# Per-head mean-square reduction of the recurrent branch moved to split F32R matmuls, with new staging buffers and handoffs

A Trainium2 kernel in raw Bass, reviewed for correctness before it was run.

## The reference

~~~python
import jax, jax.numpy as jnp
from jax import lax
import numpy as np
D_MODEL = 1024
BATCH = 1
SEQ = 256
DEPTH = 2
DEC_BATCH = 8
DEC_SEQ = 1
PAST_LEN = 1024
PAGE_SIZE = 128
HEAD_DIM = 64
DSWA_GROUPS = ((128, 1), (512, 4), (2048, 16))
HEADS_PER_GROUP = 2
A_HEADS = HEADS_PER_GROUP * len(DSWA_GROUPS)
A_WIDTH = A_HEADS * HEAD_DIM
A_OUT = HEADS_PER_GROUP * HEAD_DIM
CONV_WIDTH = 384
CONV_K = 3
C_HEADS = 4
C_DK = 64
C_DV = 64
C_WIDTH = C_HEADS * C_DK
CHUNK = 64
N_BRANCH = 3
D_FF = 4 * D_MODEL
ROPE_THETA = 10000.0
EPS = 1e-6
NEG_BIG = -1e30
LB_FLOOR = 1e-30
IN_COLS = 3 * A_WIDTH + 3 * CONV_WIDTH + 4 * C_WIDTH + N_BRANCH * D_MODEL
kernel_name = 'hybrid_dilated_conv_hgrn2_step'
def rmsnorm(x, g):
    xf = x.astype(jnp.float32)
    y = xf * lax.rsqrt(jnp.mean(xf * xf, axis=-1, keepdims=True) + EPS)
    return (y * g.astype(jnp.float32)).astype(x.dtype)
def split_in(z):
    sizes = [A_WIDTH] * 3 + [CONV_WIDTH] * 3 + [C_WIDTH] * 4 + [N_BRANCH * D_MODEL]
    idx, acc = [], 0
    for s in sizes[:-1]:
        acc += s
        idx.append(acc)
    return jnp.split(z, idx, axis=-1)
def rope(x, pos):
    half = HEAD_DIM // 2
    inv = ROPE_THETA ** (-jnp.arange(half, dtype=jnp.float32) / half)
    ang = pos.astype(jnp.float32)[:, None] * inv[None, :]
    cos = jnp.cos(ang)[None, :, None, :]
    sin = jnp.sin(ang)[None, :, None, :]
    xf = x.astype(jnp.float32)
    x1, x2 = xf[..., :half], xf[..., half:]
    return jnp.concatenate([x1 * cos - x2 * sin, x2 * cos + x1 * sin], axis=-1).astype(x.dtype)
def masked_softmax(s, valid):
    s = jnp.where(valid, s.astype(jnp.float32) * (HEAD_DIM ** -0.5), NEG_BIG)
    lse = jax.nn.logsumexp(s, axis=-1, keepdims=True)
    return jnp.exp(s - lse), lse[..., 0]
def dilated_band_attn(q, k, v, window, dil):
    bsz, T, H, dh = q.shape
    band = window // dil
    n = T // dil
    nb = -(-n // band)
    n_pad = nb * band
    def by_residue(t, front):
        t = t.reshape(bsz, n, dil, H, dh).transpose(0, 2, 1, 3, 4)
        return jnp.pad(t, ((0, 0), (0, 0), (front, n_pad - n), (0, 0), (0, 0)))
    qb = by_residue(q, 0).reshape(bsz, dil, nb, band, H, dh)
    kb = by_residue(k, band).reshape(bsz, dil, nb + 1, band, H, dh)
    vb = by_residue(v, band).reshape(bsz, dil, nb + 1, band, H, dh)
    kk = jnp.concatenate([kb[:, :, :-1], kb[:, :, 1:]], axis=3)
    vv = jnp.concatenate([vb[:, :, :-1], vb[:, :, 1:]], axis=3)
    s = jnp.einsum('brnqhd,brnkhd->brnhqk', qb, kk)
    qi = jnp.arange(band)[:, None]
    kj = jnp.arange(2 * band)[None, :]
    dist = qi + band - kj
    key_idx = jnp.arange(nb)[:, None, None] * band + kj[None] - band
    valid = (dist >= 0) & (dist <= band) & (key_idx >= 0)
    p, lse = masked_softmax(s, valid[None, None, :, None])
    o = jnp.einsum('brnhqk,brnkhd->brnqhd', p.astype(v.dtype), vv)
    o = o.reshape(bsz, dil, n_pad, H, dh)[:, :, :n].transpose(0, 2, 1, 3, 4).reshape(bsz, T, H, dh)
    lse = lse.transpose(0, 1, 2, 4, 3).reshape(bsz, dil, n_pad, H)[:, :, :n]
    lse = lse.transpose(0, 2, 1, 3).reshape(bsz, T, H)
    return o, lse
def dilated_gather_attn(q, kv_ext, window, dil, pos):
    T = q.shape[1]
    band = window // dil
    steps = jnp.arange(band + 1)
    idx = window + jnp.arange(T)[:, None] - dil * steps[None, :]
    key_pos = pos[:, None] - dil * steps[None, :]
    kv = kv_ext[:, idx]
    s = jnp.einsum('bthd,btkhd->bhtk', q, kv[:, :, :, 0])
    p, lse = masked_softmax(s, (key_pos >= 0)[None, None])
    o = jnp.einsum('bhtk,btkhd->bthd', p.astype(kv.dtype), kv[:, :, :, 1])
    return o, lse.transpose(0, 2, 1)
def hgrn2_chunked(q, log_f, k, v, s0):
    bsz, T, H, dk = q.shape
    dv = v.shape[-1]
    nc = -(-T // CHUNK)
    tp = nc * CHUNK
    def chunks(t):
        t = jnp.pad(t.astype(jnp.float32), ((0, 0), (0, tp - T), (0, 0), (0, 0)))
        return t.reshape(bsz, nc, CHUNK, H, t.shape[-1]).transpose(1, 0, 3, 2, 4)
    qc, bc, kc, vc = chunks(q), jnp.cumsum(chunks(log_f), axis=3), chunks(k), chunks(v)
    causal = jnp.tril(jnp.ones((CHUNK, CHUNK), dtype=bool))
    def step(S, inp):
        qi, bi, ki, vi = inp
        diff = bi[:, :, :, None, :] - bi[:, :, None, :, :]
        decay = jnp.exp(jnp.where(causal[:, :, None], diff, NEG_BIG))
        att = jnp.einsum('bhtc,bhsc,bhtsc->bhts', qi, ki, decay)
        o = jnp.einsum('bhts,bhsv->bhtv', att, vi) + jnp.einsum('bhtc,bhcv->bhtv', qi * jnp.exp(bi), S)
        bl = bi[:, :, -1:, :]
        S = jnp.exp(bl)[:, :, 0, :, None] * S + jnp.einsum('bhsc,bhsv->bhcv', ki * jnp.exp(bl - bi), vi)
        return S, o
    s_fin, o = lax.scan(step, s0.astype(jnp.float32), (qc, bc, kc, vc))
    o = o.transpose(1, 0, 3, 2, 4).reshape(bsz, tp, H, dv)[:, :T]
    return o, s_fin
def trunk_layer(x, pos, kv_prev, conv_prev, hgrn_prev, gather,
                w_in, b_gate, norm1, conv_w, lower, hgrn_norm, w_pa, w_pb, w_pc, w_o, norm2, w_up, w_down):
    bsz, T, _ = x.shape
    h = rmsnorm(x, norm1)
    qa, ka, va, hb, gate_b, gate_c, qc, fc, ic, og, zg = split_in(h @ w_in)
    qa = rope(qa.reshape(bsz, T, A_HEADS, HEAD_DIM), pos)
    ka = rope(ka.reshape(bsz, T, A_HEADS, HEAD_DIM), pos)
    va = va.reshape(bsz, T, A_HEADS, HEAD_DIM)
    outs, lses, new_kv = [], [], []
    for gi, (win, dil) in enumerate(DSWA_GROUPS):
        sl = slice(gi * HEADS_PER_GROUP, (gi + 1) * HEADS_PER_GROUP)
        kv_new = jnp.stack([ka[:, :, sl], va[:, :, sl]], axis=2)
        kv_ext = jnp.concatenate([kv_prev[gi], kv_new], axis=1)
        if gather:
            o_g, lse_g = dilated_gather_attn(qa[:, :, sl], kv_ext, win, dil, pos)
        else:
            o_g, lse_g = dilated_band_attn(qa[:, :, sl], ka[:, :, sl], va[:, :, sl], win, dil)
        outs.append(o_g.astype(jnp.float32))
        lses.append(lse_g)
        new_kv.append(kv_ext[:, -win:])
    wts = jax.nn.softmax(jnp.stack(lses, axis=0), axis=0)
    ya = jnp.sum(wts[..., None] * jnp.stack(outs, axis=0), axis=0)
    ya = ya.reshape(bsz, T, A_OUT).astype(x.dtype)
    u = gate_c * hb
    u_ext = jnp.concatenate([conv_prev, u], axis=1)
    conv = sum(conv_w[j] * u_ext[:, j:j + T] for j in range(CONV_K))
    yb = gate_b * conv
    new_conv = u_ext[:, -(CONV_K - 1):]
    zf = fc.astype(jnp.float32).reshape(bsz, T, C_HEADS, C_DK)
    lb = lower.reshape(C_HEADS, C_DK)
    log_f = jnp.logaddexp(jnp.log(jnp.maximum(lb, LB_FLOOR)), jnp.log1p(-lb) + jax.nn.log_sigmoid(zf))
    kgate = (1.0 - lb) * jax.nn.sigmoid(-zf)
    oc, s_fin = hgrn2_chunked(qc.reshape(bsz, T, C_HEADS, C_DK), log_f, kgate,
                              ic.reshape(bsz, T, C_HEADS, C_DV), hgrn_prev)
    oc = oc * lax.rsqrt(jnp.mean(oc * oc, axis=-1, keepdims=True) + EPS)
    oc = oc * hgrn_norm.astype(jnp.float32).reshape(C_HEADS, C_DV)
    oc = oc * jax.nn.silu(og.astype(jnp.float32).reshape(bsz, T, C_HEADS, C_DV))
    yc = oc.reshape(bsz, T, C_WIDTH).astype(x.dtype)
    g = jax.nn.sigmoid((zg + b_gate).astype(jnp.float32)).reshape(bsz, T, N_BRANCH, D_MODEL)
    mix = g[:, :, 0] * (ya @ w_pa) + g[:, :, 1] * (yb @ w_pb) + g[:, :, 2] * (yc @ w_pc)
    x = x + mix.astype(x.dtype) @ w_o
    h2 = rmsnorm(x, norm2)
    x = x + jnp.square(jax.nn.relu(h2 @ w_up)) @ w_down
    return x, (new_kv[0], new_kv[1], new_kv[2], new_conv, s_fin.astype(x.dtype))
def setup_inputs(seed: int = 0) -> dict:
    key = jax.random.key(seed)
    ks = jax.random.split(key, 24)
    d = D_MODEL
    def nrm(k, shape, scale=1.0):
        return jax.random.normal(k, shape, jnp.float32) * scale
    def kv_shape(win):
        return (DEPTH, DEC_BATCH, win, 2, HEADS_PER_GROUP, HEAD_DIM)
    return {
        'x_prompt': nrm(ks[0], (BATCH, SEQ, d)),
        'x_sample': nrm(ks[1], (DEC_BATCH, DEC_SEQ, d)),
        'cache_kv_w128': nrm(ks[2], kv_shape(DSWA_GROUPS[0][0])),
        'cache_kv_w512': nrm(ks[3], kv_shape(DSWA_GROUPS[1][0])),
        'cache_kv_w2048': nrm(ks[4], kv_shape(DSWA_GROUPS[2][0])),
        'state_conv': nrm(ks[5], (DEPTH, DEC_BATCH, CONV_K - 1, CONV_WIDTH)),
        'state_hgrn': nrm(ks[6], (DEPTH, DEC_BATCH, C_HEADS, C_DK, C_DV), 0.3),
        'w_in': nrm(ks[7], (DEPTH, d, IN_COLS), d ** -0.5),
        'b_gate': nrm(ks[8], (DEPTH, N_BRANCH * d), 0.1),
        'norm1': 1.0 + nrm(ks[9], (DEPTH, d), 0.05),
        'conv_w': nrm(ks[10], (DEPTH, CONV_K, CONV_WIDTH), CONV_K ** -0.5),
        'hgrn_lb': nrm(ks[11], (DEPTH, C_WIDTH), 0.5),
        'hgrn_norm': 1.0 + nrm(ks[12], (DEPTH, C_WIDTH), 0.05),
        'w_pa': nrm(ks[13], (DEPTH, A_OUT, d), A_OUT ** -0.5),
        'w_pb': nrm(ks[14], (DEPTH, CONV_WIDTH, d), CONV_WIDTH ** -0.5),
        'w_pc': nrm(ks[15], (DEPTH, C_WIDTH, d), C_WIDTH ** -0.5),
        'w_o': nrm(ks[16], (DEPTH, d, d), d ** -0.5),
        'norm2': 1.0 + nrm(ks[17], (DEPTH, d), 0.05),
        'w_up': nrm(ks[18], (DEPTH, d, D_FF), d ** -0.5),
        'w_down': nrm(ks[19], (DEPTH, D_FF, d), D_FF ** -0.5),
        'norm_f': 1.0 + nrm(ks[20], (d,), 0.05),
    }
def reference(x_prompt, x_sample, cache_kv_w128, cache_kv_w512, cache_kv_w2048, state_conv, state_hgrn,
              w_in, b_gate, norm1, conv_w, hgrn_lb, hgrn_norm, w_pa, w_pb, w_pc, w_o, norm2, w_up, w_down,
              norm_f):
    sm = jax.nn.softmax(hgrn_lb.astype(jnp.float32), axis=0)
    lower = jnp.cumsum(sm, axis=0) - sm[0:1]
    bp, tp = x_prompt.shape[:2]
    bs, ts = x_sample.shape[:2]
    pos_p = jnp.arange(tp, dtype=jnp.int32)
    pos_s = PAST_LEN + jnp.arange(ts, dtype=jnp.int32)
    caches = (cache_kv_w128, cache_kv_w512, cache_kv_w2048)
    xp, xs = x_prompt, x_sample
    new_p = [[] for _ in range(5)]
    new_s = [[] for _ in range(5)]
    for l in range(DEPTH):
        params = (w_in[l], b_gate[l], norm1[l], conv_w[l], lower[l], hgrn_norm[l], w_pa[l], w_pb[l],
                  w_pc[l], w_o[l], norm2[l], w_up[l], w_down[l])
        zero_kv = [jnp.zeros((bp, win, 2, HEADS_PER_GROUP, HEAD_DIM), xp.dtype) for win, _ in DSWA_GROUPS]
        xp, st_p = trunk_layer(xp, pos_p, zero_kv, jnp.zeros((bp, CONV_K - 1, CONV_WIDTH), xp.dtype),
                               jnp.zeros((bp, C_HEADS, C_DK, C_DV), xp.dtype), False, *params)
        xs, st_s = trunk_layer(xs, pos_s, [c[l] for c in caches], state_conv[l], state_hgrn[l], True, *params)
        for i in range(5):
            new_p[i].append(st_p[i])
            new_s[i].append(st_s[i])
    y_prompt = rmsnorm(xp, norm_f)
    y_sample = rmsnorm(xs, norm_f)
    kvp128, kvp512, kvp2048, conv_p, hgrn_p = [jnp.stack(s, axis=0) for s in new_p]
    kvs128, kvs512, kvs2048, conv_s, hgrn_s = [jnp.stack(s, axis=0) for s in new_s]
    return (y_prompt, y_sample, kvp128, kvp512, kvp2048, conv_p, hgrn_p, kvs128, kvs512, kvs2048, conv_s, hgrn_s)
_drawn_inputs = setup_inputs
def setup_inputs(seed=0):
    import zlib
    import numpy as np
    out = dict(_drawn_inputs(seed))
    spreads = {}
    factors = {'hgrn_norm': 2.861}
    for name, (base, spread) in spreads.items():
        noise = np.random.default_rng([zlib.crc32(name.encode()), seed]).standard_normal(out[name].shape)
        drawn = base * np.exp(spread * noise) if base else spread * noise
        out[name] = __import__('jax').numpy.asarray(drawn.astype(out[name].dtype))
    for name, factor in factors.items():
        out[name] = (out[name] * factor).astype(out[name].dtype)
    return out
~~~

## The kernel before

This version passed the check below.

Parts that the change does not touch are left out, as marked.

~~~python
from contextlib import ExitStack
import numpy as np
import concourse.bass as bass
from concourse import mybir
F32 = mybir.dt.float32
F32R = mybir.dt.float32r
U32 = mybir.dt.uint32
ALU = mybir.AluOpType
ACT = mybir.ActivationFunctionType
AX_X = mybir.AxisListType.X
P = 128
D_MODEL, DEPTH, PROMPT, SAMPLES, PAST = 1024, 2, 256, 8, 1024
TOK = PROMPT + SAMPLES
KT = D_MODEL // P
HD = 64
HALF = P // 2
GROUPS = ((128, 1), (512, 4), (2048, 16))
NG = len(GROUPS)
BAND = 128
ROW_BLOCKS = 3
CLASSES = 4
ROW_KEYS = ROW_BLOCKS * P
D_FF = 4 * D_MODEL
FT = D_FF // P
EPS = 1e-6
LB_FLOOR = 1e-30
NEG = -1e30
SCALE = HD ** -0.5
ROW = 2 * 2 * HD
CT_Q, CT_K, CT_V, CT_HB, CT_GB, CT_GC, CT_CQ, CT_CF, CT_CI, CT_CO, CT_GATE = 0, 3, 6, 9, 12, 15, 18, 20, 22, 24, 26
N_GATE = 24
PAIR_ORDER = [10, 9, 11, 12, 0, 1, 2, 3, 4, 5, 6, 7, 8] + list(range(13, 25))
CT_OF_OUT = [2 * c + h for c in PAIR_ORDER for h in range(2)]
OUT_OF_CT = {ct: o for o, ct in enumerate(CT_OF_OUT)}
BRANCHES, BRANCH_GATE = ((1, 3), (4, 2), (0, 1)), (1, 2, 0)
BT = 6
U_IN, U_O, U_UP, U_DN, UNITS = 0, 58, 66, 98, 130
ALONE = 42
UNIT_KINDS = [("in", o) for o in range(ALONE)]
for _i in range(KT // 2):
    UNIT_KINDS += [("in", ALONE + 2 * _i), ("in", ALONE + 2 * _i + 1), ("br", 2 * _i), ("br", 2 * _i + 1)]
UNIT_OF = {kind: u for u, kind in enumerate(UNIT_KINDS)}
O_IN, O_O, O_UP, O_DN, OUTS = 0, 50, 58, 90, 98
RING = 4
LINE = 8
PAIRS = UNITS // 2
LEVELS = [1, 2, 4, 8, 16, 32, 64, 128]
L_LAST, L_FOLD = 0, 2 * HALF
FOLD_AT = {i: L_FOLD + 4 * sum(HALF // LEVELS[j - 1] for j in range(2, i)) for i in range(2, 9)}
L_COLS = FOLD_AT[8]
LV_SLOTS = 4
VALUE_PARTS = range(0, 4), range(4, 6)
LEVELS_AT = ((10, (2, 3)), (12, (4, 5)), (14, (6,)), (17, (7, 8)))
TURNS = (
# ... lines 55 to 68 left out
TURN = {name: i for i, name in enumerate(TURNS)}
BANK_TURNS = [len(TURNS[b::4]) for b in range(4)]
OTHER_SIGNAL = {f"branch {m} 2" for m in range(KT)}
READY_TURNS = [sum(name not in OTHER_SIGNAL for name in TURNS[b::4]) for b in range(4)]
READY_INDEX = {name: sum(t not in OTHER_SIGNAL for t in TURNS[i % 4:i + 1:4]) for name, i in TURN.items()}
DVE_STEPS, ACT_STEPS, POOL_STEPS = 22, 1, 71
ZW = 256
C_G1, C_G2, C_BG, C_CW, C_HN, C_LB, C_OM, NPAR = 0, 8, 16, 40, 49, 51, 53, 55
K_ONE, K_ID, K_REV, K_BLK, K_COS, K_SIN, K_DIAG, K_HSEL, K_OWN, K_SEL = 0, 128, 256, 384, 512, 776, 1040, 1064, 1192, 1196
NCONST = 1064 + 128 + 36
# ... lines 79 to 82 left out
def trunk(nc, io):
    with ExitStack() as ctx:
        def sb(name, shape, dt=F32, stack=ctx):
            return stack.enter_context(nc.sbuf_tensor(name, shape, dt))
        def sem(name):
            return ctx.enter_context(nc.semaphore(name))
# ... lines 89 to 91 left out
        x = sb("x", [P, KT, TOK])
        sb("before_h", [P, 6 * LINE])
        h_hi = sb("h_hi", [P, KT, TOK], F32R)
        h_lo = sb("h_lo", [P, KT, TOK], F32R)
        consts = sb("consts", [P, NCONST])
        bands = sb("bands", [P, 2 * ROW_KEYS])
        levels = sb("levels", [P, L_COLS])
        par = sb("par", [P, DEPTH, NPAR])
        cur = sb("cur", [P, NPAR])
        hlb = sb("hlb", [P, DEPTH, 2])
        lb_tmp = sb("lb_tmp", [P, 8, 2])
        eps = sb("eps", [P, 1])
        std_probe = sb("std_probe", [P, 1])
        tok_std = sb("tok_std", [P, 2, 3])
        rstd = sb("rstd", [P, TOK])
        sq = sb("sq", [P, TOK])
        sq_sum = sb("sq_sum", [P, TOK])
        zeros = sb("zeros", [P, ZW])
        conv_in = sb("conv_in", [P, 3, 2 + PROMPT])
        sb("before_gates", [P, 7 * LINE])
        with ExitStack() as early:
            gates = sb("gates", [P, N_GATE, TOK], stack=early)
            z = sb("z", [P, CT_GATE, TOK], stack=early)
            av_tm = sb("av_tm", [P, 2 + CLASSES, P], stack=early)
            q_classes = sb("q_classes", [P, NG, PROMPT], stack=early)
            v_classes = sb("v_classes", [P, CLASSES, NG - 1, HALF], stack=early)
            qkv_s = sb("qkv_s", [3 * NG * SAMPLES, P], stack=early)
            s_cols = sb("s_cols", [P, 16, SAMPLES], stack=early)
            kg = sb("kg", [P, 2, TOK], stack=early)
            v_tm = sb("v_tm", [P, 2, 2, P], stack=early)
            v_s = sb("v_s", [2 * SAMPLES, P], stack=early)
            o_c = sb("o_c", [P, 2, TOK], stack=early)
            y_a = sb("y_a", [P, TOK], stack=early)
            f_s = sb("f_s", [P, 2, SAMPLES], stack=early)
            state_p = sb("state_p", [P, 2, HD], stack=early)
            conv_s = sb("conv_s", [P, 3, SAMPLES, 2], stack=early)
            conv_u = sb("conv_u", [P, 3, SAMPLES], stack=early)
# ... lines 129 to 134 left out
            s_stat = sb("s_stat", [2 * SAMPLES, 3], stack=early)
            new_pv = sb("new_pv", [P, NG, SAMPLES], stack=early)
            ya_new = sb("ya_new", [P, SAMPLES], stack=early)
            stat = sb("stat", [P, 2, 4], stack=early)
            s_att = sb("s_att", [P, 2 * P], stack=early)
            v_cache = sb("v_cache", [P, SAMPLES, NG, P], stack=early)
            with ExitStack() as s:
                cum_f = sb("cum_f", [P, 2, PROMPT], stack=s)
                suf_f = sb("suf_f", [P, 2, PROMPT], stack=s)
                q_lv = sb("q_lv", [P, 2, 2, PROMPT], stack=s)
                k_lv = sb("k_lv", [P, LV_SLOTS, 2, P], stack=s)
                att = sb("att", [P, 2, 4, P], stack=s)
                att_far = sb("att_far", [P, 2, 2, P], stack=s)
                k_tm = sb("k_tm", [P, 2, 2, P], stack=s)
                state_s = sb("state_s", [P, SAMPLES, 2, HD], stack=s)
            with ExitStack() as s:
                probs = sb("probs", [P, 2, 2, ROW_KEYS], stack=s)
                probs_t = sb("probs_t", [P, 4 * ROW_BLOCKS, P], stack=s)
            sb("shared_region", [P, 48 * P], stack=early)
            with ExitStack() as s:
                k_cache = sb("k_cache", [P, SAMPLES, NG, P], stack=s)
            sb("before_y_hi", [P, 4 * LINE], stack=early)
            y_hi = sb("y_hi", [P, BT, TOK], F32R, stack=early)
            sb("before_y_lo", [P, 2 * LINE], stack=early)
            y_lo = sb("y_lo", [P, BT, TOK], F32R, stack=early)
        with ExitStack() as s:
            sb("gates_below", [P, N_GATE, TOK], stack=s)
            mix_hi = sb("mix_hi", [P, KT, TOK], F32R, stack=s)
            mix_lo = sb("mix_lo", [P, KT, TOK], F32R, stack=s)
            gated = sb("gated", [P, 2, 3, TOK], stack=s)
            mix = sb("mix", [P, 2, TOK], stack=s)
        a_hi = sb("a_hi", [P, FT, TOK], F32R)
        a_lo = sb("a_lo", [P, FT, TOK], F32R)
        u_relu = sb("u_relu", [P, RING, TOK])
        a_full = sb("a_full", [P, RING, TOK])
        w_hi, w_lo = (t[:, :, :, 0:P] for t in (w_hi_rows, w_lo_rows))
        sample_parts = gates[:, 10:12, :].rearrange("p a t -> p (a t)")
# ... lines 172 to 190 left out
        ones = consts[:, K_ONE:K_ONE + P]
        blk = consts[:, K_BLK:K_BLK + P]
        cos = consts[:, K_COS:K_COS + TOK]
        sin = consts[:, K_SIN:K_SIN + TOK]
        diag = consts[0:16, K_DIAG:K_DIAG + 24]
        hsel = consts[0:16, K_HSEL:K_HSEL + P]
        main = [ctx.enter_context(nc.psum_tensor(f"main{i}", [P, 512], F32)) for i in range(4)]
        small = [ctx.enter_context(nc.psum_tensor(f"small{i}", [P, 512], F32)) for i in range(4)]
        gain_in, x_in = sem("gain_in"), [sem(f"x_in{i}") for i in range(4)]
        params_in, hlb_in, consts_in = sem("params_in"), sem("hlb_in"), sem("consts_in")
        levels_in, bands_in = sem("levels_in"), sem("bands_in")
        ones_set = sem("ones_set")
# ... lines 203 to 227 left out
        v_tm_ready = sem("v_tm_ready")
        v_out, v_rows_in = sem("v_out"), sem("v_rows_in")
        v_s_ready = sem("v_s_ready")
        level_ready = sem("level_ready")
        level_used = sem("level_used")
        masked = sem("masked")
        far_ready = sem("far_ready")
        outer_ready = sem("outer_ready")
        state_s_ready = sem("state_s_ready")
        q_wide_ready = sem("q_wide_ready")
        state_rows_ready = sem("state_rows_ready")
        state_s_used = sem("state_s_used")
        state_in = sem("state_in")
        final_keys = sem("final_keys")
        k_tm_ready = sem("k_tm_ready")
        state_p_ready = sem("state_p_ready")
        o_prompt_ready, o_ready = sem("o_prompt_ready"), sem("o_ready")
        o_sq_ready = sem("o_sq_ready")
        o_std = sem("o_std")
        silu_ready = sem("silu_ready")
        o_scaled = sem("o_scaled")
        o_inv = sem("o_inv")
        yc_ready = sem("yc_ready")
        halves_swapped = sem("halves_swapped")
        q_out, q_rows_in = sem("q_out"), [sem("q_rows_in0"), sem("q_rows_in1")]
        roped = sem("roped")
        conv_in_ready = sem("conv_in_ready")
        yb_ready = sem("yb_ready")
        conv_new_ready = sem("conv_new_ready")
        av_tm_ready = sem("av_tm_ready")
        s_cols_ready = sem("s_cols_ready")
        v_classes_ready = sem("v_classes_ready")
        q_classes_ready = sem("q_classes_ready")
        s_rows_copied = sem("s_rows_copied")
        q_heads_ready = sem("q_heads_ready")
        keys_in, values_in = sem("keys_in"), sem("values_in")
        keys_clear = sem("keys_clear")
# ... lines 265 to 287 left out
        def use_bank(pe, l, name):
            i = TURN[name]
            pe.wait_ge(bank_taken[i % 4], l * BANK_TURNS[i % 4] + i // 4 + 1)
            return small[i % 4]
        def done(ins, name):
            ins.then_inc(bank_ready[TURN[name] % 4], 1)
        def take(eng, l, name):
# ... lines 295 to 321 left out
        PIECES = [(p, slice(2 * i, 2 * i + 2)) for i in range(2) for p in range(2)]
        PIECES += [(0, slice(4, 6)), (0, slice(6, 8)), (1, slice(4, 8))]
        PIECE_DONE = (5, 6)
        TILES_FOR = (0, 2, 4, 5)
# ... lines 326 to 344 left out
        STORES, STATE_STORES = 11, 6
        WARM = 8
        SHIFTS = 56
# ... lines 348 to 524 left out
        def _(pe):
# ... lines 526 to 548 left out
            def unit_lo_last(u, out):
# ... lines 550 to 556 left out
                return last
            def unit(slot, out, rhs_hi, rhs_lo, k0, nk, wk0=0, start=True, stop=True, per_k=None):
                for k in range(nk):
                    if per_k is not None:
# ... lines 561 to 640 left out
            def attend(l):
                pe.wait_ge(probs_t_ready, l * 3 + 3)
                bank = use_bank(pe, l, "attend")
                for part in range(2):
# ... lines 645 to 649 left out
                    for c in range(2):
                        for h in range(2):
                            rows = slice(h * HD, (h + 1) * HD)
                            first = part * P + c * HALF
                            mm = pe.matmul(bank[rows, first:first + HALF], av_tm[:, 2 + part * 2 + c, rows],
                                           probs_t[:, (h * 2 + part) * ROW_BLOCKS + 2, c * HALF:c * HALF + HALF],
                                           start=False, stop=c == 1)
                done(mm, "attend")
            def norm1_squares(l):
                if l:
# ... lines 660 to 663 left out
                bank = use_bank(pe, l, "norm1")
                pe.matmul(bank[:, 0:TOK], ones, sq_sum[:, :], start=True, stop=False)
                pe.wait_ge(late_squares, 1)
                done(pe.matmul(bank[:, 0:TOK], ones, sq[:, :], start=False, stop=True), "norm1")
            def opening(l):
                for k0, nk in ((0, KT - 1), (KT - 1, 1)):
# ... lines 670 to 682 left out
            def between(l, u):
                if u == 8:
                    pe.wait_ge(consts_in, 16)
                    pe.wait_ge(s_cols_ready, l * 3 + 1)
                    transposes(l, "sample values T", [(0, s_cols[:, 3 * NG:3 * NG + 2, :].rearrange("p a b -> p (a b)"))])
# ... lines 688 to 696 left out
                if u == 19:
# ... lines 698 to 706 left out
                    for hp in range(2):
                        for h in range(2):
                            rows = slice(h * HD, (h + 1) * HD)
                            c = hp * PROMPT
                            pe.matmul(bank[rows, c:c + P], v_tm[:, 0, hp, rows], att[:, h, hp * 2, :],
                                      start=True, stop=True)
                            pe.matmul(bank[rows, c + P:c + 2 * P], v_tm[:, 0, hp, rows], att_far[:, h, hp, :],
                                      start=True, stop=False)
                            mm = pe.matmul(bank[rows, c + P:c + 2 * P], v_tm[:, 1, hp, rows], att[:, h, hp * 2 + 1, :],
                                           start=False, stop=True)
                    done(mm, "recurrence")
                    pe.wait_ge(q_classes_ready, l + 1)
                    scores(l, 0)
# ... lines 720 to 722 left out
                if u == 23:
                    pe.wait_ge(k_tm_ready, l + 1)
                    bank = use_bank(pe, l, "state")
                    for hp in range(2):
                        for h in range(2):
                            rows = slice(h * HD, (h + 1) * HD)
                            for tb in range(2):
                                mm = pe.matmul(bank[rows, hp * HD:(hp + 1) * HD], k_tm[:, tb, hp, rows],
                                               v_tm[:, tb, hp, rows], start=tb == 0, stop=tb == 1)
                    done(mm, "state")
                    sample_rows(l)
                    z_ready(pe, l, CT_V + NG - 1)
                    pe.wait_ge(v_classes_ready, l + 1)
                    for i, parts in enumerate(VALUE_PARTS):
                        transposes(l, f"attention values T {i}", [
                            ((b - parts.start) * P, z[:, CT_V, b * P:b * P + P] if b < 2 else
                             v_classes[:, b - 2, :, :].rearrange("p g i -> p (g i)")) for b in parts])
                if u == 30:
                    pe.wait_ge(o_sq_ready, l + 1)
                    for hp in range(2):
                        bank = use_bank(pe, l, f"head norm {hp}")
                        done(pe.matmul(bank[:, 0:TOK], blk, z[:, CT_CF + hp, :], start=True, stop=True),
                             f"head norm {hp}")
                    pe.wait_ge(s_scored, l + 1)
                    pe.wait_ge(q_heads_ready, l + 1)
                    name = "sample scores T"
                    bank = use_bank(pe, l, name)
                    for g in range(NG):
                        pe.transpose(bank[0:16, g * P:g * P + P], sc[:, g, :, :].rearrange("p b h -> p (b h)"), ident)
                    for g in range(NG):
                        c = NG * P + g * SAMPLES
                        mm = pe.matmul(bank[0:16, c:c + SAMPLES], q_heads[:, g, :, :].rearrange("p b h -> p (b h)"),
                                       s_cols[:, NG + g, :], start=True, stop=True)
                    done(mm, name)
                if u == 32:
                    pe.wait_ge(weighed, l * 4 + 4)
                    blocks = [probs[:, h, part, b * P:b * P + P]
                              for h in range(2) for part in range(2) for b in range(ROW_BLOCKS)]
                    for i in range(3):
                        transposes(l, f"probs T {i}", [(j * P, t) for j, t in enumerate(blocks[4 * i:4 * i + 4])])
                if u == 35:
# ... lines 764 to 768 left out
                    for g in range(NG):
                        wait_ends(pe)
                        pe.transpose(bank[:, g * 16:g * 16 + 16], s_rows[:, g * P:g * P + P], ident[0:16, 0:16])
                    done(pe.matmul(bank[:, 64:64 + NG * SAMPLES], hsel, new_sc[:, :, :].rearrange("p g b -> p (g b)"),
                                   start=True, stop=True), name)
                if u == 37:
                    pe.wait_ge(s_probs_t, l + 1)
# ... lines 776 to 778 left out
                    for c in range(2):
                        for g, (win, dil) in enumerate(GROUPS):
                            n = min(BAND, PAST // dil)
                            for j in range(4):
                                b = c * 4 + j
                                mm = pe.matmul(bank[j * 32:j * 32 + 2, c * P:c * P + P], pr_s[0:n, g, b, :],
                                               v_cache[0:n, b, g, :], start=g == 0, stop=g == NG - 1)
                    done(mm, name)
                if u == 39:
                    pe.wait_ge(s_att_ready, l + 2)
# ... lines 789 to 794 left out
            for l in range(DEPTH):
                for u, (kind, n) in enumerate(UNIT_KINDS):
# ... lines 797 to 813 left out
                    for j, (k0, nk) in enumerate(BRANCHES):
# ... lines 815 to 818 left out
                        if j < 2:
                            done(mm, f"branch {n} {j}")
                    mm.then_inc(w_used, 1)
                early = KT - 3
# ... lines 823 to 881 left out
        def _(act):
            def split_hi(l, u, k=KT, need=None, landed=None):
                act.wait_ge(raw_landed[raw_slot(u // 2)], (raw_landings(l, u // 2) if landed is None else landed) * 16)
                act.wait_ge(w_used, l * UNITS + u + 1 if need is None else need)
                act.activation(w_hi[:, slot(l, u), 0:k, :], raw_of(u, k), ACT.Copy).then_inc(w_hi_ready, 1)
            def piece_split_hi(i):
                act.wait_ge(piece_landed[i], 16)
# ... lines 889 to 893 left out
            def norm_hi(l, n, k):
# ... lines 895 to 898 left out
                g = (C_G1, C_G2, C_G1)[n]
                act.activation(h_hi[:, k, :], x[:, k, :], ACT.Copy, scale=cur[:, g + k:g + k + 1]).then_inc(h_hi_ready, 1)
            def norm_std(l, n):
                name = ("norm1", "norm2")[n]
# ... lines 903 to 907 left out
            def copy_bank(l, name, dst, src_of, signal):
                bank = take(act, l, name)
                act.activation(dst, src_of(bank), ACT.Copy).then_inc(signal, 1)
            def between(l, u, step, freed):
                if u == 2:
                    z_ready(act, l, CT_CF + 1)
                    step(act.activation(kg[:, :, :], z[:, CT_CF:CT_CF + 2, :], ACT.Sigmoid, scale=-1.0))
                    act.activation(z[:, CT_CF:CT_CF + 2, :], z[:, CT_CF:CT_CF + 2, :], ACT.Sigmoid)\
                       .then_inc(sigmoids, 1)
                if u == 5:
                    z_ready(act, l, CT_CQ + 1)
                    act.activation(q_first[:, :, :, 0:P], z[:, CT_CQ:CT_CQ + 2, 0:PROMPT].rearrange(
                        "p a (b c) -> p a b c", b=2), ACT.Copy).then_inc(q_first_ready, 1)
                if u == 6:
                    act.wait_ge(kg_ready, l + 1)
                    act.activation(first_back, kg[:, :, P:2 * P][:, :, ::-1], ACT.Copy).then_inc(keys_back, 1)
                if u == 7:
                    z_ready(act, l, CT_CI + 1)
                    act.activation(s_cols[:, 3 * NG:3 * NG + 2, :], z[:, CT_CI:CT_CI + 2, PROMPT:TOK], ACT.Copy)\
                       .then_inc(s_cols_ready, 1)
                    act.activation(values_back, z[:, CT_CI:CT_CI + 2, P:2 * P][:, :, ::-1], ACT.Copy)\
                       .then_inc(v_back_ready, 1)
                if u == 8:
# ... lines 931 to 935 left out
                for at, i0, i1, c0, c1 in ((12, 0, 2, 0, 4), (13, 2, 4, 0, 4), (14, 0, 4, 4, 6)):
                    if u == at:
                        z_ready(act, l, CT_Q + c1 - 1)
                        for i in range(i0, i1):
                            own, other = (slice(n * HD // 2, (n + 1) * HD // 2) for n in (i, i ^ 1))
                            act.activation(swapped_qk[own, c0:c1, :], z[other, CT_Q + c0:CT_Q + c1, :], ACT.Copy)\
                               .then_inc(halves_swapped, 1)
                if u == 18:
                    z_ready(act, l, CT_V + NG - 1)
                    act.activation(s_cols[:, 2 * NG:3 * NG, :], z[:, CT_V:CT_V + NG, PROMPT:TOK], ACT.Copy)\
                       .then_inc(s_cols_ready, 1)
                if u == 21:
                    act.activation(v_classes[:, :, :, :].rearrange("p r g i -> p g r i"),
                                   by_class(z[:, CT_V + 1:CT_V + NG, 0:PROMPT]), ACT.Copy).then_inc(v_classes_ready, 1)
                if u == 15:
                    copy_bank(l, "values T", v_tm[:, :, :, :].rearrange("p t h c -> p (t h c)"),
# ... lines 952 to 958 left out
                if u == 19:
                    act.wait_ge(roped, l + 1)
                    act.activation(s_cols[:, 0:2 * NG, :], z[:, CT_Q:CT_V, PROMPT:TOK], ACT.Copy).then_inc(s_cols_ready, 1)
                    act.activation(q_classes[:, :, :].rearrange("p a (r i) -> p a r i", r=CLASSES),
                                   by_class(z[:, CT_Q:CT_K, 0:PROMPT]), ACT.Copy).then_inc(q_classes_ready, 1)
                if u == 20:
                    act.wait_ge(stored, l * STORES * 16 + 16)
# ... lines 966 to 979 left out
                if u == 26:
                    for i, parts in enumerate(VALUE_PARTS):
                        name = f"attention values T {i}"
                        copy_bank(l, name, av_tm[:, parts.start:parts.stop, :].rearrange("p b c -> p (b c)"),
                                  lambda b: b[:, 0:len(parts) * P], av_tm_ready)
                        freed(name, av_tm_ready, 2 * l + i + 1)
                for at, part in ((23, 0), (25, 1)):
                    if u == at:
                        act.wait_ge(maxed, l * 2 + part + 1)
                        for h in range(2):
                            act.activation(probs[:, h, part, :], probs[:, h, part, :], ACT.Exp, bias=stat[:, h, part:part + 1],
                                           accum_out=stat[:, h, 2 + part:3 + part]).then_inc(exped, 1)
                for at, part in ((27, 0), (28, 1)):
                    if u == at:
                        act.wait_ge(probs_ready, l + 1)
                        for h in range(2):
                            act.activation(probs[:, h, part, :], probs[:, h, part, :], ACT.Copy,
                                           scale=stat[:, h, part:part + 1]).then_inc(weighed, 1)
                if u == 31:
                    for hp in range(2):
                        copy = f"head norm {hp}"
                        bank = take(act, l, copy)
                        act.activation(z[:, CT_CI + hp, :], bank[:, 0:TOK], ACT.Sqrt, bias=eps[:, 0:1])\
                           .then_inc(o_std, 1)
                        freed(copy, o_std, 2 * l + hp + 1)
                if u == 32:
                    act.wait_ge(s_rows_ready, l + 1)
                    act.activation(s_rows[:, :], s_rows[:, :], ACT.Exp, bias=s_stat[:, 0:1],
                                   accum_out=s_stat[:, 1:2]).then_inc(s_exped, 1)
                if u == 33:
                    for i in range(3):
                        copy_bank(l, f"probs T {i}", probs_t[:, 4 * i:4 * i + 4, :].rearrange("p b c -> p (b c)"),
                                  lambda b: b[:, :], probs_t_ready)
                        freed(f"probs T {i}", probs_t_ready, l * 3 + i + 1)
                if u == 37:
                    act.wait_ge(yb_ready, l + 1)
                    act.activation(y_hi[:, 1:4, :], z[:, CT_GB:CT_GB + 3, :], ACT.Copy).then_inc(y_hi_ready, 1)
                    act.wait_ge(yc_ready, 2 * l + 2)
                    act.activation(y_hi[:, 4:6, :], o_c[:, :, :], ACT.Copy).then_inc(y_hi_ready, 1)
                if u == 38:
                    copy_bank(l, "sample attend", s_att[:, :], lambda b: b[:, 0:2 * P], s_att_ready)
                    freed("sample attend", s_att_ready, l + 2)
                if u == 41:
                    act.wait_ge(ya_ready, l * 2 + 2)
                    act.activation(y_hi[:, 0, :], y_a[:, :], ACT.Copy).then_inc(y_hi_ready, 1)
            def square(k):
                act.activation(square_of(k), x[:, k, :], ACT.Square).then_inc(squared, 1)
# ... lines 1027 to 1030 left out
            for l in range(DEPTH):
# ... lines 1032 to 1035 left out
                if l == 0:
# ... lines 1037 to 1049 left out
                    piece_split_hi(6)
                    act.dma_start(consts[:, K_ID:NCONST], io["consts"][:, K_ID:NCONST]).then_inc(consts_in, 16)
                    act.dma_start(levels[:, :], io["levels"]).then_inc(levels_in, 16)
                    norm_std(l, 0)
# ... lines 1054 to 1065 left out
                for u, (kind, n) in enumerate(UNIT_KINDS):
# ... lines 1067 to 1083 left out
                    if kind == "br":
                        act.wait_ge(mix_ready, l * KT + n + 1)
                        act.activation(mix_hi[:, n, :], mix[:, n % 2, :], ACT.Copy).then_inc(mix_hi_ready, 1)
                for m in range(KT):
                    norm_hi(l, 1, m)
                    split_hi(l, U_O + m + 4)
                norm_std(l, 1)
                with act.Fori(0, FT // 4) as i:
                    for j in range(4):
# ... lines 1093 to 1096 left out
                        act.activation(a_hi[:, bass.ds(i * 4 + j, 1), :].rearrange("p a t -> p (a t)"),
                                       a_full[:, j, :], ACT.Copy).then_inc(a_hi_ready, 1)
                        v = U_UP + j + 4
                        split_hi(l, v, need=l * UNITS + i * 4 + v + 1,
# ... lines 1101 to 1121 left out
        def _(dve):
            def split_lo(l, u, k=KT, ready=None):
                dve.wait_ge(w_hi_ready, l * UNITS + u + 1 if ready is None else ready)
                dve.tensor_tensor(w_lo[:, slot(l, u), 0:k, :], raw_of(u, k), w_hi[:, slot(l, u), 0:k, :].bitcast(F32),
                                  ALU.subtract).then_inc(w_lo_ready, 1)
            def piece_split_lo(i):
                dve.wait_ge(piece_hi, i + 1)
                dve.tensor_tensor(piece_of(w_lo, i), piece_raw(i).rearrange("p k (u n) -> p k u n", u=2),
                                  piece_of(w_hi, i).bitcast(F32), ALU.subtract).then_inc(piece_lo, 1)
                if i in PIECE_DONE:
                    dve.wait_ge(piece_lo, i + 1)
                    dve.sem_inc(w_lo_ready, 2)
            def norm_lo(l, n, k):
                g = (C_G1, C_G2, C_G1)[n]
                dve.wait_ge(h_hi_ready, l * 2 * KT + n * KT + k + 1)
                dve.scalar_tensor_tensor(h_lo[:, k, :], x[:, k, :], cur[:, g + k:g + k + 1],
                                         h_hi[:, k, :].bitcast(F32), ALU.mult, ALU.subtract).then_inc(h_ready, 1)
            def last_tile(l):
                dve.wait_ge(w_used, l * UNITS + 4)
# ... lines 1141 to 1162 left out
            def bounds():
# ... lines 1164 to 1174 left out
                dve.wait_ge(lb_step, 5)
                dve.tensor_tensor(lb_tmp[:, 6, :], lb_tmp[:, 3, :], lb_tmp[:, 1, :], ALU.subtract).then_inc(lb_step, 1)
                dve.wait_ge(lb_step, 6)
                for d in range(DEPTH):
# ... lines 1179 to 1182 left out
            for l in range(DEPTH):
# ... lines 1184 to 1187 left out
                def mask_first_levels():
                    dve.wait_ge(consts_in, 16)
                    dve.wait_ge(levels_in, 16)
                    dve.wait_ge(att_clear, l + 1)
# ... lines 1192 to 1225 left out
                def mask_scores(part):
                    for h in range(2):
# ... lines 1228 to 1232 left out
                        dve.sem_inc(bank_taken[TURN[name] % 4], 1)
                    dve.reduce_max(stat[:, :, part:part + 1], probs[:, :, part, :], AX_X, negate=True).then_inc(maxed, 1)
                def sample_sums(g):
                    dve.wait_ge(s_mult, l * NG + g + 1)
# ... lines 1237 to 1278 left out
                for at, (kind, u) in enumerate(UNIT_KINDS):
# ... lines 1280 to 1358 left out
                    if u == 31:
# ... lines 1360 to 1365 left out
                        step(dve.reduce_sum(s_rows[:, NG * P:NG * P + NG], new_sc[:, :, :], AX_X))
                        dve.reduce_max(s_stat[:, 0:1], s_rows[:, :], AX_X, negate=True).then_inc(s_rows_ready, 1)
                    if u == 32:
                        dve.wait_ge(s_exped, l + 1)
# ... lines 1370 to 1389 left out
                    if u == 38:
                        for i, (lo_, n) in enumerate(((1, 3), (4, 2))):
                            dve.wait_ge(y_hi_ready, 3 * l + i + 1)
                            src = z[:, CT_GB:CT_GB + 3, :] if i == 0 else o_c[:, :, :]
                            dve.tensor_tensor(y_lo[:, lo_:lo_ + n, :], src, y_hi[:, lo_:lo_ + n, :].bitcast(F32),
                                              ALU.subtract).then_inc(y_ready, 1)
                    if u == 40:
                        bank = take(dve, l, "sample attend T")
# ... lines 1398 to 1436 left out
                dve.tensor_tensor(mix_lo[:, KT - 1, :], mix[:, s, :], mix_hi[:, KT - 1, :].bitcast(F32),
                                  ALU.subtract).then_inc(mix_lo_ready, 1)
                split_lo(l, U_O + 2)
                for m in range(KT):
# ... lines 1441 to 1450 left out
                with dve.Fori(0, FT // 4) as i:
                    for j in range(4):
# ... lines 1453 to 1460 left out
                        dve.tensor_tensor(a_lo[:, at, :].rearrange("p a t -> p (a t)"), a_full[:, j, :],
                                          a_hi[:, at, :].rearrange("p a t -> p (a t)").bitcast(F32),
                                          ALU.subtract).then_inc(a_ready, 1)
                for n in range(FT):
                    u = U_DN + n
# ... lines 1466 to 1488 left out
        def _(pool):
# ... lines 1490 to 1517 left out
            for l in range(DEPTH):
# ... lines 1519 to 1580 left out
                pool.sem_inc(q_heads_ready, 1)
                pool.wait_ge(outer_ready, l + 1)
                pool.tensor_tensor(state_s[:, :, :, :], state_s[:, :, :, :], kv_outer, ALU.add)\
                    .then_inc(state_s_ready, 1)
                pool.wait_ge(keys_in, l * NG * 16 + NG * 16)
                for i in range(2):
                    pool.wait_ge(q_rows_in[i], l * 16 + 16)
                for g, (win, dil) in enumerate(GROUPS):
                    n = min(BAND, PAST // dil)
                    pool.tensor_tensor(k_cache[0:n, :, g, :], k_cache[0:n, :, g, :], q_rows[0:n, :, g, :], ALU.mult)\
                        .then_inc(s_mult, 1)
                pool.wait_ge(o_prompt_ready, l + 1)
                pool.wait_ge(o_ready, l + 1)
                pool.tensor_tensor(z[:, CT_CF:CT_CF + 2, :], o_c[:, :, :], o_c[:, :, :], ALU.mult).then_inc(o_sq_ready, 1)
                z_ready(pool, l, CT_GC + 2)
                pool.wait_ge(stored, l * STORES * 16 + 16)
                pool.tensor_tensor(conv_in[:, :, 2:2 + PROMPT], z[:, CT_HB:CT_HB + 3, 0:PROMPT],
                                   z[:, CT_GC:CT_GC + 3, 0:PROMPT], ALU.mult)
                step(pool.tensor_tensor(conv_u[:, :, :], z[:, CT_HB:CT_HB + 3, PROMPT:TOK],
                                        z[:, CT_GC:CT_GC + 3, PROMPT:TOK], ALU.mult))
                wait_ends(pool)
                pool.tensor_copy(conv_new[:, :, :, 0], conv_s[:, :, :, 1])
                pool.tensor_copy(conv_new[:, :, :, 1], conv_u[:, :, :]).then_inc(conv_new_ready, 1)
                acc, part = z[:, CT_GC:CT_GC + 3, :], z[:, CT_HB:CT_HB + 3, :]
                for tap in (2, 1, 0):
                    w = cur[:, C_CW + tap * 3:C_CW + tap * 3 + 3].unsqueeze(2)
                    to = acc if tap == 2 else part
                    pool.tensor_tensor(to[:, :, 0:PROMPT], conv_in[:, :, tap:tap + PROMPT],
                                       w.to_broadcast([P, 3, PROMPT]), ALU.mult)
                    step(pool.tensor_tensor(to[:, :, PROMPT:TOK], conv_u[:, :, :] if tap == 2 else conv_s[:, :, :, tap],
                                            w.to_broadcast([P, 3, SAMPLES]), ALU.mult))
                    if tap < 2:
                        step(pool.tensor_tensor(acc, acc, part, ALU.add))
                pool.tensor_tensor(z[:, CT_GB:CT_GB + 3, :], z[:, CT_GB:CT_GB + 3, :], z[:, CT_GC:CT_GC + 3, :],
                                   ALU.mult).then_inc(yb_ready, 1)
                pool.wait_ge(o_inv, 2 * l + 2)
                pool.tensor_tensor(o_c[:, :, :], o_c[:, :, :], z[:, CT_CI:CT_CI + 2, :], ALU.mult).then_inc(o_scaled, 1)
                def mix_half(m):
                    pool.wait_ge(mix_hi_ready, l * KT + m + 1)
                    pool.tensor_tensor(mix_lo[:, m, :], mix[:, m % 2, :], mix_hi[:, m, :].bitcast(F32),
                                       ALU.subtract).then_inc(mix_lo_ready, 1)
                for m in range(KT - 1):
                    for j in range(3):
# ... lines 1624 to 1683 left out
def kernel(x_prompt, x_sample, cache_kv_w128, cache_kv_w512, cache_kv_w2048, state_conv, state_hgrn,
# ... lines 1685 to 1687 left out
    A = np.ascontiguousarray
# ... lines 1689 to 1717 left out
    io = {n: nc.dram_tensor(f"in_{n}", a.shape, mybir.dt.from_np(a.dtype), kind="ExternalInput").ap()
          for n, a in arrays.items()}
    io |= {n: nc.dram_tensor(f"out_{n}", s, F32, kind="ExternalOutput").ap() for n, s in outs.items()}
    io["v_scratch"] = nc.dram_tensor("v_scratch", (SAMPLES, 2 * P), F32, kind="Internal").ap()
    io["q_scratch"] = nc.dram_tensor("q_scratch", (SAMPLES, NG * P), F32, kind="Internal").ap()
# ... lines 1723 to 1732 left out
~~~

## The change

The head norm of the recurrent branch sums squares within each head by a matmul against the block matrix `blk`. The change replaces the plain fp32 matmul with two F32R matmuls accumulated in PSUM: one on the rounded squares, one on the remainder. ScalarE makes the high half and a one-time F32R copy of `blk`, and GpSimd makes the low half. The split squares are placed in the region already shared by the recurrence and attention scratch, so that only `blk_r` takes new SBUF.

~~~diff
--- before.py
+++ after.py
@@ -106,8 +106,9 @@
         rstd = sb("rstd", [P, TOK])
         sq = sb("sq", [P, TOK])
         sq_sum = sb("sq_sum", [P, TOK])
         zeros = sb("zeros", [P, ZW])
+        blk_r = sb("blk_r", [P, P], F32R)
         conv_in = sb("conv_in", [P, 3, 2 + PROMPT])
         sb("before_gates", [P, 7 * LINE])
         with ExitStack() as early:
             gates = sb("gates", [P, N_GATE, TOK], stack=early)
@@ -149,8 +150,9 @@
                 state_s = sb("state_s", [P, SAMPLES, 2, HD], stack=s)
             with ExitStack() as s:
                 probs = sb("probs", [P, 2, 2, ROW_KEYS], stack=s)
                 probs_t = sb("probs_t", [P, 4 * ROW_BLOCKS, P], stack=s)
+                o_sq_split = sb("o_sq_split", [P, 2, 2, TOK], F32R, stack=s)
             sb("shared_region", [P, 48 * P], stack=early)
             with ExitStack() as s:
                 k_cache = sb("k_cache", [P, SAMPLES, NG, P], stack=s)
             sb("before_y_hi", [P, 4 * LINE], stack=early)
@@ -242,8 +244,9 @@
         k_tm_ready = sem("k_tm_ready")
         state_p_ready = sem("state_p_ready")
         o_prompt_ready, o_ready = sem("o_prompt_ready"), sem("o_ready")
         o_sq_ready = sem("o_sq_ready")
+        blk_ready, o_sq_hi, o_sq_lo = sem("blk_ready"), sem("o_sq_hi"), sem("o_sq_lo")
         o_std = sem("o_std")
         silu_ready = sem("silu_ready")
         o_scaled = sem("o_scaled")
         o_inv = sem("o_inv")
@@ -737,12 +740,14 @@
                         transposes(l, f"attention values T {i}", [
                             ((b - parts.start) * P, z[:, CT_V, b * P:b * P + P] if b < 2 else
                              v_classes[:, b - 2, :, :].rearrange("p g i -> p (g i)")) for b in parts])
                 if u == 30:
-                    pe.wait_ge(o_sq_ready, l + 1)
+                    pe.wait_ge(blk_ready, 1)
+                    pe.wait_ge(o_sq_lo, l + 1)
                     for hp in range(2):
                         bank = use_bank(pe, l, f"head norm {hp}")
-                        done(pe.matmul(bank[:, 0:TOK], blk, z[:, CT_CF + hp, :], start=True, stop=True),
+                        pe.matmul(bank[:, 0:TOK], blk_r[:, :], o_sq_split[:, 0, hp, :], start=True, stop=False)
+                        done(pe.matmul(bank[:, 0:TOK], blk_r[:, :], o_sq_split[:, 1, hp, :], start=False, stop=True),
                              f"head norm {hp}")
                     pe.wait_ge(s_scored, l + 1)
                     pe.wait_ge(q_heads_ready, l + 1)
                     name = "sample scores T"
@@ -994,8 +999,15 @@
                         act.wait_ge(probs_ready, l + 1)
                         for h in range(2):
                             act.activation(probs[:, h, part, :], probs[:, h, part, :], ACT.Copy,
                                            scale=stat[:, h, part:part + 1]).then_inc(weighed, 1)
+                if u == 28:
+                    if l == 0:
+                        act.wait_ge(consts_in, 16)
+                        act.activation(blk_r[:, :], blk, ACT.Copy).then_inc(blk_ready, 1)
+                    act.wait_ge(o_sq_ready, l + 1)
+                    act.activation(o_sq_split[:, 0, :, :], z[:, CT_CF:CT_CF + 2, :], ACT.Copy)\
+                       .then_inc(o_sq_hi, 1)
                 if u == 31:
                     for hp in range(2):
                         copy = f"head norm {hp}"
                         bank = take(act, l, copy)
@@ -1595,8 +1607,11 @@
                 z_ready(pool, l, CT_GC + 2)
                 pool.wait_ge(stored, l * STORES * 16 + 16)
                 pool.tensor_tensor(conv_in[:, :, 2:2 + PROMPT], z[:, CT_HB:CT_HB + 3, 0:PROMPT],
                                    z[:, CT_GC:CT_GC + 3, 0:PROMPT], ALU.mult)
+                pool.wait_ge(o_sq_hi, l + 1)
+                pool.tensor_tensor(o_sq_split[:, 1, :, :], z[:, CT_CF:CT_CF + 2, :],
+                                   o_sq_split[:, 0, :, :].bitcast(F32), ALU.subtract).then_inc(o_sq_lo, 1)
                 step(pool.tensor_tensor(conv_u[:, :, :], z[:, CT_HB:CT_HB + 3, PROMPT:TOK],
                                         z[:, CT_GC:CT_GC + 3, PROMPT:TOK], ALU.mult))
                 wait_ends(pool)
                 pool.tensor_copy(conv_new[:, :, :, 0], conv_s[:, :, :, 1])
~~~

## The check

The check is the build for the chip, then a run in the instruction-level simulator with its race detector on. The run must end, and the outputs must be finite and agree with the reference within bounds. The ways it can end:

A. it passes
B. a data race: two accesses to the same memory (SBUF, PSUM or DRAM) that nothing orders, a PSUM bank conflict among them
C. a semaphore race: a wait that different increments can meet, or an increment or clear that is not ordered with a wait and can change what the wait sees
D. deadlock or hang: instructions wait on each other for ever, whether the build finds the cycle, the simulator stops, or the run times out
E. NaN or inf turns up in an output or on the way
F. wrong values: finite, but they differ from the reference by more than the check allows
G. a read of memory that was never written or still holds another tile's data, or an access out of bounds
H. the build refuses the kernel: no space, an operand or instruction that the hardware rules do not allow, or a check of the builder such as low-precision accumulation
I. the chip stops the program with an error

## The review, before the run

**Overlay of `o_sq_split`.** This place deserves the least trust. In fp32 columns of the shared region, the first layout is `cum_f` 0–512, `suf_f` –1024, `q_lv` –2048, `k_lv` –3072, `att` –4096, `att_far` –4608, `k_tm` –5120 and `state_s` –6144. The second layout is `probs` 0–1536, `probs_t` –3072 and the new buffer 3072–4128, since 2·2·264 = 1056. It fits under `shared_region` (48·128 = 6144). It now covers all of `att` and the first 32 columns of `att_far`, which no tensor of the second layout covered before.

- Within a layer, the last reader shown of `att` and `att_far` is the "recurrence" group on TensorE at u == 19. ScalarE writes the high half only after `act.wait_ge(o_sq_ready, l + 1)`. GpSimd raises that after `pool.wait_ge(o_prompt_ready, l + 1)`, which by its name follows the evacuation of that bank. The low half is written later still.
- Across layers, VectorE refills `att` after `dve.wait_ge(att_clear, l + 1)`, so it is cleared once per layer. The clear is hidden.
- If GpSimd clears at the head or tail of its layer, it comes after `pool.wait_ge(o_inv, 2 * l + 2)`. That wait should follow the square roots of both head-norm banks, and so both matmuls that read the split.
- A clear between u == 19 and u == 28 of the previous layer would be spoiled by this overlay. The visible GpSimd code in that span holds none.
- `att_far` is presumably rewritten in full each layer, because layer 0 starts from unwritten memory with the same code.

**The squares in `z[:, CT_CF:CT_CF + 2, :]`.** GpSimd writes them, ScalarE reads them after `o_sq_ready`, and GpSimd reads them again after `o_sq_hi`. That last wait also closes GpSimd's read of its own earlier write. The later `gated` overlay covers z tiles 16–21. Its writers follow the branch matmuls, which need `yc_ready` and hence the head norm.

**Semaphores.** `blk_ready` rises once and is waited at 1. `o_sq_hi` and `o_sq_lo` rise once per layer from one engine each and are waited at l + 1. TensorE waits only on `o_sq_lo`, which is raised after GpSimd has waited on `o_sq_hi`, so both halves are ordered. No new instruction is wrapped in `step`, so `POOL_STEPS` and `ACT_STEPS` stay right.

**Deadlock.** ScalarE now stalls at u == 28 on `o_sq_ready`.
- That needs the sample output behind `o_ready`. The last visible TensorE work before u == 30 is at u == 23, `sample_rows` among it, so TensorE need not run past the stall.
- ScalarE splits weights about four units ahead, so VectorE can reach roughly iteration 28. An `o_ready` raised later than that on VectorE could close a cycle.
- GpSimd's low half also waits for `CT_GC + 2`, which is output 25. With four main banks, unit 29 already needs that bank drained, so the wait at u == 30 adds no cycle.
- `stored` at the same count is already awaited by ScalarE at u == 20.

**PSUM.** Each `head norm` bank holds one group: start=True, stop=False, then start=False, stop=True over the same 264 columns. `done` is on the second matmul only, and matmuls finish in order.

**Operand rules.** Both operands are F32R and are written by engines with F32R outputs. The GpSimd form with `.bitcast(F32)` and `ALU.subtract` matches the existing `mix_half`. ScalarE's Copy into F32R matches `mix_hi`. The output spans all 128 partitions. The Trainium skill page "ScalarE: Activation LUTs" says copy is in every table set, so no extra table switch appears.

**Initialised reads.** `blk` lies inside the DMA from `K_ID`, and `consts_in` is waited at 16. All 264 columns of the squares were already read by the old matmul.

**Numerics.** The square root takes no scale, so `blk` must carry 1/64, which is a power of two and exact. High plus low recovers nearly full fp32.

**Space.** `blk_r` adds 512 bytes per partition. The total rests on hidden allocations, so a small risk remains.

Chances: A 77, B 8, C 1, D 5, E 1, F 4, G 1, H 3, I 0.

Forecast: A

## The result

The version passed the check.

## An earlier try

An earlier version of this change failed with a data race:

~~~text
RaceCondition: Single-core race (core 0)
WRITE(y_hi) without proper synchronization with prior op READ(k_cache) which is DVE instruction #130, but this WRITE is only synchronized with DVE instructions through #129.
Prior Instruction I-7692 : DVE TensorReduce wait:S[s_mult]>=1 out=[dt.float32@sc_set:[[48, 128], [1, 16]]] in=[dt.float32@k_cache_set:[[3072, 128], [384, 8], [64, 2], [1, 64]]] op=AluOpType.add axis=AxisListType.X 
Current Instruction I-6281 : ACT Activation wait:S[o_sq_ready]>=1 out=[dt.float32r@y_hi_set:[[1584, 128], [1, 528]]] in=[dt.float32@z_set+5280:[[6864, 128], [1, 528]], 0, 1, 0] func=ActivationFunctionType.Copy  update:S[o_sq_hi]++1
~~~

From that version to this one:

~~~diff
--- before.py
+++ after.py
@@ -145,18 +145,19 @@
                 q_lv = sb("q_lv", [P, 2, 2, PROMPT], stack=s)
                 k_lv = sb("k_lv", [P, LV_SLOTS, 2, P], stack=s)
                 att = sb("att", [P, 2, 4, P], stack=s)
                 att_far = sb("att_far", [P, 2, 2, P], stack=s)
                 k_tm = sb("k_tm", [P, 2, 2, P], stack=s)
                 state_s = sb("state_s", [P, SAMPLES, 2, HD], stack=s)
             with ExitStack() as s:
                 probs = sb("probs", [P, 2, 2, ROW_KEYS], stack=s)
                 probs_t = sb("probs_t", [P, 4 * ROW_BLOCKS, P], stack=s)
+                o_sq_split = sb("o_sq_split", [P, 2, 2, TOK], F32R, stack=s)
             sb("shared_region", [P, 48 * P], stack=early)
             with ExitStack() as s:
                 k_cache = sb("k_cache", [P, SAMPLES, NG, P], stack=s)
             sb("before_y_hi", [P, 4 * LINE], stack=early)
             y_hi = sb("y_hi", [P, BT, TOK], F32R, stack=early)
             sb("before_y_lo", [P, 2 * LINE], stack=early)
             y_lo = sb("y_lo", [P, BT, TOK], F32R, stack=early)
         with ExitStack() as s:
             sb("gates_below", [P, N_GATE, TOK], stack=s)
@@ -738,20 +739,20 @@
                     for i, parts in enumerate(VALUE_PARTS):
                         transposes(l, f"attention values T {i}", [
                             ((b - parts.start) * P, z[:, CT_V, b * P:b * P + P] if b < 2 else
                              v_classes[:, b - 2, :, :].rearrange("p g i -> p (g i)")) for b in parts])
                 if u == 30:
                     pe.wait_ge(blk_ready, 1)
                     pe.wait_ge(o_sq_lo, l + 1)
                     for hp in range(2):
                         bank = use_bank(pe, l, f"head norm {hp}")
-                        pe.matmul(bank[:, 0:TOK], blk_r[:, :], y_hi[:, hp, :], start=True, stop=False)
-                        done(pe.matmul(bank[:, 0:TOK], blk_r[:, :], y_lo[:, hp, :], start=False, stop=True),
+                        pe.matmul(bank[:, 0:TOK], blk_r[:, :], o_sq_split[:, 0, hp, :], start=True, stop=False)
+                        done(pe.matmul(bank[:, 0:TOK], blk_r[:, :], o_sq_split[:, 1, hp, :], start=False, stop=True),
                              f"head norm {hp}")
                     pe.wait_ge(s_scored, l + 1)
                     pe.wait_ge(q_heads_ready, l + 1)
                     name = "sample scores T"
                     bank = use_bank(pe, l, name)
                     for g in range(NG):
                         pe.transpose(bank[0:16, g * P:g * P + P], sc[:, g, :, :].rearrange("p b h -> p (b h)"), ident)
                     for g in range(NG):
                         c = NG * P + g * SAMPLES
@@ -998,19 +999,19 @@
                         act.wait_ge(probs_ready, l + 1)
                         for h in range(2):
                             act.activation(probs[:, h, part, :], probs[:, h, part, :], ACT.Copy,
                                            scale=stat[:, h, part:part + 1]).then_inc(weighed, 1)
                 if u == 28:
                     if l == 0:
                         act.wait_ge(consts_in, 16)
                         act.activation(blk_r[:, :], blk, ACT.Copy).then_inc(blk_ready, 1)
                     act.wait_ge(o_sq_ready, l + 1)
-                    act.activation(y_hi[:, 0:2, :], z[:, CT_CF:CT_CF + 2, :], ACT.Copy)\
+                    act.activation(o_sq_split[:, 0, :, :], z[:, CT_CF:CT_CF + 2, :], ACT.Copy)\
                        .then_inc(o_sq_hi, 1)
                 if u == 31:
                     for hp in range(2):
                         copy = f"head norm {hp}"
                         bank = take(act, l, copy)
                         act.activation(z[:, CT_CI + hp, :], bank[:, 0:TOK], ACT.Sqrt, bias=eps[:, 0:1])\
                            .then_inc(o_std, 1)
                         freed(copy, o_std, 2 * l + hp + 1)
                 if u == 32:
@@ -1602,20 +1603,20 @@
                         .then_inc(s_mult, 1)
                 pool.wait_ge(o_prompt_ready, l + 1)
                 pool.wait_ge(o_ready, l + 1)
                 pool.tensor_tensor(z[:, CT_CF:CT_CF + 2, :], o_c[:, :, :], o_c[:, :, :], ALU.mult).then_inc(o_sq_ready, 1)
                 z_ready(pool, l, CT_GC + 2)
                 pool.wait_ge(stored, l * STORES * 16 + 16)
                 pool.tensor_tensor(conv_in[:, :, 2:2 + PROMPT], z[:, CT_HB:CT_HB + 3, 0:PROMPT],
                                    z[:, CT_GC:CT_GC + 3, 0:PROMPT], ALU.mult)
                 pool.wait_ge(o_sq_hi, l + 1)
-                pool.tensor_tensor(y_lo[:, 0:2, :], z[:, CT_CF:CT_CF + 2, :],
-                                   y_hi[:, 0:2, :].bitcast(F32), ALU.subtract).then_inc(o_sq_lo, 1)
+                pool.tensor_tensor(o_sq_split[:, 1, :, :], z[:, CT_CF:CT_CF + 2, :],
+                                   o_sq_split[:, 0, :, :].bitcast(F32), ALU.subtract).then_inc(o_sq_lo, 1)
                 step(pool.tensor_tensor(conv_u[:, :, :], z[:, CT_HB:CT_HB + 3, PROMPT:TOK],
                                         z[:, CT_GC:CT_GC + 3, PROMPT:TOK], ALU.mult))
                 wait_ends(pool)
                 pool.tensor_copy(conv_new[:, :, :, 0], conv_s[:, :, :, 1])
                 pool.tensor_copy(conv_new[:, :, :, 1], conv_u[:, :, :]).then_inc(conv_new_ready, 1)
                 acc, part = z[:, CT_GC:CT_GC + 3, :], z[:, CT_HB:CT_HB + 3, :]
                 for tap in (2, 1, 0):
                     w = cur[:, C_CW + tap * 3:C_CW + tap * 3 + 3].unsqueeze(2)
                     to = acc if tap == 2 else part
~~~

## Which parts matter

Each of these was run through the same check:

- the change without its part at lines 741 to 744 (from `pe.wait_ge(o_sq_ready, l + 1)`) of the kernel before: passed the check
- the change without its part at lines 998 to 998 (from `if u == 31:`) of the kernel before: deadlocked ("DeadlockException: Deadlock detected! / simulate(): machine quiescent with 11 timeline(s) still parked — deadlock: /   core 0 I-1689: parked on SemWait { wait: SyncWait { sync_type: semaphore, id: 177, ant_name: Some("blk_ready"), wait_mode: sem_ge_imm, wait_value: Some(1), wait_reg: None }, receive_overhead_ns: 12 }")

## Why

**Placement.** The earlier try decides this point. It put the halves in `y_hi[:, 0:2, :]` and `y_lo[:, 0:2, :]` and failed with a race: the ScalarE write to `y_hi` was not ordered after VectorE's read of `k_cache`.

Counted from the start of the first overlay layout, `k_cache` begins at fp32 column 6144. `y_hi` begins 32 columns later, so the high half covered `k_cache` columns 32–560. The reduction in the message reads 128 columns out of every 384, so inside that range it reads 32–127 and 384–511.

ScalarE waited on `o_sq_ready`. GpSimd raises that after its multiplies into `k_cache`, but this says nothing of VectorE's `sample_sums`, which waits on `s_mult` by itself. The low half lay over `k_cache` in the same way; the shown message does not report it.

The passing version keeps the same waits and moves only the bytes. `o_sq_split` follows `probs` and `probs_t` (1536 + 1536), so it lies at 3072–4128. That is over `att` (3072–4096) and the first 32 columns of `att_far`, well short of 6144.

The last reader shown of those two is the "recurrence" matmuls at u == 19. GpSimd runs `pool.wait_ge(o_prompt_ready, l + 1)` before it raises `o_sq_ready`, and ScalarE waits for that before it writes. The line that raises `o_prompt_ready` is not shown; the race-free run is the evidence that the order `k_cache` lacked exists here.

**Reuse in the next layer.** ScalarE takes both "head norm" banks at u == 31, after the matmuls that read the split. Its layer-1 write, and GpSimd's after `pool.wait_ge(o_sq_hi, l + 1)`, therefore follow the layer-0 reads. VectorE refills `att` after `dve.wait_ge(att_clear, l + 1)`. The code that raises `att_clear` is not shown; the race-free run is the evidence there.

**Handoffs.** `o_sq_lo` is raised after GpSimd has waited on `o_sq_hi`, so TensorE's single wait covers both halves. Waiting on `o_sq_hi` alone would leave the low half unordered (not run).

`blk_ready` rises once and is waited at 1 in both layers. A wait at l + 1 would hang in the second layer (not run).

With the ScalarE block at u == 28 left out, the run deadlocked. The shown waiter is parked on `blk_ready`, which is TensorE's first wait at u == 30. The increment it needs stood at u == 28 in ScalarE's code, and no other shown line raises that semaphore. This is a missing producer, not a cycle.

**ScalarE's new stall.** It waits at u == 28 for `o_sq_ready`. The full run ended, so what GpSimd needs for it does not depend on later ScalarE work. The line that raises `o_ready` is not shown.

**Accumulation.** The first matmul has `start=True, stop=False`, the second `start=False, stop=True`, over the same columns, and `done` is on the second. The Trainium skill page "PSUM — Partial Sum Buffer" states that a start clears the bank's written bits in the quadrants written, and that a later write without it adds where the bit is set, as the first matmul sets it here. By that page, a start on the second would keep only the remainder on a chip (not run).

**The old matmul kept.** With the TensorE part left out, the check also passed. ScalarE and GpSimd still wrote the split there, so while TensorE does not read the split, those writes need no TensorE wait on `o_sq_lo` to be race-free. Both forms of the head norm meet the bounds.

The evidence does not settle which of the two is more accurate or faster, nor the values inside `blk`.

## On a chip

The pass leaves open how the chip rounds into F32R and multiplies such operands, and so how much of fp32 the two halves recover; nothing shown measures that. It also leaves open whether ScalarE's wait at u == 28 costs time, since no timing is shown.

## The review in hindsight

The forecast was right. The step that decided it was counting both overlay layouts in columns, finding `o_sq_split` at 3072–4128 over `att` and the start of `att_far`, and then asking for the last reader of those tensors. The answer was the "recurrence" group, closed by `pool.wait_ge(o_prompt_ready, l + 1)` ahead of `o_sq_ready`. The earlier try shows that this was the right question, because with the same waits over other bytes the write raced with a reader of `k_cache`.

The review also named the overlay as the place of least trust and gave the largest chance after a pass to a race, which is how the earlier try failed. It marked the clear of `att` as hidden and left open where `o_ready` is raised; the runs cover both without showing the lines. Its deadlock argument stayed conditional on where VectorE raises `o_ready`, and only the run settled that. No real flaw is seen.

## What to carry to other kernels

When a new buffer is laid over scratch that other phases use, work out its byte range in each layout, list the last reader of every tensor underneath, and find a wait that covers that reader. A semaphore from the engine that last wrote a tensor does not by itself cover a different engine still reading it: the same waits raced over `k_cache` and held over `att`. For each new semaphore, also find the line that raises it; with the block that raised `blk_ready` left out, the run deadlocked.
